# A change to a kernel

A Trainium2 kernel in raw Bass. Each change is traced through the code before it is run; then its result is given, and at the end why.

## The inputs

From the reference program:

~~~python
D_MODEL = 1024
BATCH = 1
SEQ = 256
DEPTH = 2
DEC_BATCH = 1
DEC_SEQ = 32
PAST_LEN = 256
CHUNK = 64
BLOCK = 16
GLA_HEADS = 4
GLA_DK = 48
GLA_DV = 96
GLA_GATE_RANK = 16
GLA_TAU = 16.0
HG_HEADS = 4
HG_DK = 64
HG_DV = 96
RG_WIDTH = 256
RG_BLOCKS = 4
RG_BLOCK_DIM = RG_WIDTH // RG_BLOCKS
RG_CONV = 4
RG_C = 8.0
MIX_WIDTH = GLA_HEADS * GLA_DV + HG_HEADS * HG_DV + RG_WIDTH
MEM_LEN = 256
XA_HEADS = 4
XA_DH = D_MODEL // XA_HEADS
D_FF = 2816
N_EXPERTS = 8
TOP_K = 2
N_DENSE = (DEPTH + 1) // 2
N_MOE = DEPTH // 2
EPS = 1e-6
IN_SIZES = (GLA_HEADS * GLA_DK, GLA_HEADS * GLA_DK, GLA_HEADS * GLA_DV, GLA_HEADS * GLA_DV, GLA_GATE_RANK,
            HG_HEADS * HG_DK, HG_HEADS * HG_DK, HG_HEADS * HG_DV, HG_HEADS * HG_DV,
            RG_WIDTH, RG_WIDTH)
IN_WIDTH = sum(IN_SIZES)
kernel_name = 'hymba_gla_hgrn2_rglru_stream_step'
~~~

The reference program's inputs, by name, type and shape:

~~~text
x_prompt: float32 [1, 256, 1024]
x_sample: float32 [1, 32, 1024]
state_gla: float32 [2, 1, 4, 48, 96]
state_hgrn: float32 [2, 1, 4, 64, 96]
state_rglru: float32 [2, 1, 256]
state_conv: float32 [2, 1, 3, 256]
cache_mem_k: float32 [2, 1, 256, 4, 256]
cache_mem_v: float32 [2, 1, 256, 4, 256]
mem_prompt: float32 [1, 256, 1024]
norm_mix: float32 [2, 1024]
norm_xattn: float32 [2, 1024]
norm_ffn: float32 [2, 1024]
norm_mem: float32 [2, 1024]
norm_final: float32 [1024]
w_in: float32 [2, 1024, 2960]
gla_wa2: float32 [2, 16, 192]
gla_ba: float32 [2, 192]
gla_onorm: float32 [2, 384]
hg_lb: float32 [2, 256]
hg_onorm: float32 [2, 384]
rg_conv_w: float32 [2, 4, 256]
rg_conv_b: float32 [2, 256]
rg_wr: float32 [2, 4, 64, 64]
rg_br: float32 [2, 256]
rg_wi: float32 [2, 4, 64, 64]
rg_bi: float32 [2, 256]
rg_lambda: float32 [2, 256]
w_out: float32 [2, 1024, 1024]
xa_wq: float32 [2, 1024, 1024]
xa_wk: float32 [2, 1024, 1024]
xa_wv: float32 [2, 1024, 1024]
xa_wo: float32 [2, 1024, 1024]
ffd_w1: float32 [1, 1024, 2816]
ffd_w3: float32 [1, 1024, 2816]
ffd_w2: float32 [1, 2816, 1024]
moe_router: float32 [1, 1024, 8]
moe_w1: float32 [1, 8, 1024, 2816]
moe_w3: float32 [1, 8, 1024, 2816]
moe_w2: float32 [1, 8, 2816, 1024]
~~~

## The kernel

This version passes the check below. Parts that the changes do not touch are left out, as marked.

~~~python
from contextlib import ExitStack
import numpy as np
import concourse.bass as bass
from concourse import mybir
F32 = mybir.dt.float32
F32R = mybir.dt.float32r
I32 = mybir.dt.int32
U32 = mybir.dt.uint32
ALU = mybir.AluOpType
ACT = mybir.ActivationFunctionType
AX = mybir.AxisListType
P = 128
D = 1024
KD = D // P
TP, TS = 256, 32
T = TP + TS
TILES = [(0, 128), (128, 128), (256, 32)]
LAYERS = 2
# ... lines 19 to 27 left out
STEPS = FT // 2
NE = 8
EPS = 1e-6
CH = 32
NCH = T // CH
LEVELS = [16, 8, 4, 2, 1]
C = 96
MAXR = -(-T // C)
GQ, GK, GV, GR, GA, HQ, HF, HI, HGT, RX, RGT, INW = (
    0, 192, 384, 768, 1152, 1168, 1424, 1680, 2064, 2448, 2704, 2960)
SLOT = 2048
RING = 11
DSLOTS = 3
UNITS_E = 3 * STEPS
SPLITS = 3
# ... lines 43 to 67 left out
def chunk_plan():
    plan = [("x", "V")] * 6 + [("par", "V")] * 2
    for l in range(LAYERS):
# ... lines 71 to 74 left out
        plan += [("kdt", "A")] * 3 + [("kv", "A")] * 11
        plan += [("oss", "A")] * 8
        plan += [("out", "V")] * 8
        plan += [("wq", "V")] * 8 + [("kt", "V")] * 8 + [("pt", "A")] * 6 + [("ox", "V")] * 8 + [("wo", "V")] * 8
# ... lines 79 to 85 stand in the diff
for _i, (_tag, _e) in enumerate(PLAN):
    CHUNK_NO[_tag, sum(1 for t, _ in PLAN[:_i] if t == _tag)] = _i
def emptied(tag, n):
    i = CHUNK_NO[tag, n]
    return sum(1 for _, e in PLAN[:i + 1] if e == PLAN[i][1])
def layer_program(nc, x_prompt, x_sample, state_gla, state_hgrn, state_rglru, state_conv, cache_mem_k, cache_mem_v,
                  mem_prompt, norm_mix, norm_xattn, norm_ffn, norm_mem, norm_final, w_in, gla_wa2, gla_ba,
                  gla_onorm, hg_lb, hg_onorm, rg_conv_w, rg_conv_b, rg_wr, rg_br, rg_wi, rg_bi, rg_lambda, w_out,
                  xa_wq, xa_wk, xa_wv, xa_wo, ffd_w1, ffd_w3, ffd_w2, moe_router, moe_w1, moe_w3, moe_w2,
                  y_prompt, y_sample, gla_p, hgrn_p, rglru_p, conv_p, mem_k_p, mem_v_p, gla_s, hgrn_s, rglru_s,
# ... lines 96 to 107 stand in the diff
            n = int(np.prod(dims))
            flat = base[:, off:off + n]
            if len(dims) == 1:
                return flat
            names = " ".join("abcd"[i] for i in range(len(dims)))
            return flat.rearrange(f"p ({names}) -> p {names}", **{"abcd"[i]: dims[i] for i in range(1, len(dims))})
        ring = sb("ring", [P, RING * SLOT])
        xT = sb("xT", [P, KD, T])
        hT = sb("hT", [P, KD, T])
# ... lines 117 to 120 left out
        low = sb("low", [P, 9792])
        s_init = sb("s_init", [P, PAIRS, DV])
        s_fin = sb("s_fin", [P, 2, PAIRS, DV])
        ident = sb("ident", [P, P])
# ... lines 125 to 134 left out
        small = sb("small", [P, 32])
        drv = sb("drv", [P, 64])
        att = sb("att", [P, 2, 16])
# ... lines 138 to 143 stand in the diff
        k_t = view(ring, UP + 1152, PAIRS, T)
        b_t = view(ring, UP + 2304, PAIRS, T)
# ... lines 146 to 178 left out
        htok = view(low, 0, 3, D)
        a_tok = view(low, 4608, 2, 2 * P)
# ... lines 181 to 187 stand in the diff
        gd = view(low, 8008, 3, NE)
# ... lines 189 to 201 stand in the diff
        a_lo = over("a_lo", [P, 2, 2, C], at["low"] + 4 * 8640)
        h_hi = over("h_hi", [P, KD, T], at["low"])
        xa_lo = over("xa_lo", [P, KD, T], at["hT"])
# ... lines 205 to 210 left out
        mg_hi = over("mg_hi", [P, KD, MEM], at["low"] + 4 * 7488)
        mg_lo = over("mg_lo", [P, KD, MEM], at["ring"] + 4 * (UP + 13056))
        kvw_hi = [over("kvw_hi0", [P, SLOT], at["sq"]), over("kvw_hi1", [P, SLOT], at["hT"])]
# ... lines 214 to 219 stand in the diff
        unit_in = [sem(f"unit_in{i}") for i in range(DSLOTS)]
        moe_in = [sem(f"moe_in{i}") for i in range(RING)]
# ... lines 222 to 225 left out
        const_ok = sem("const_ok")
# ... lines 227 to 230 left out
        y_stored = sem("y_stored")
        work_zeroed = sem("work_zeroed")
        chunk_ready = sem("chunk_ready")
        act_emptied = sem("act_emptied")
        dve_emptied = sem("dve_emptied")
# ... lines 236 to 247 left out
        normed = sem("normed")
# ... lines 249 to 282 left out
        msel_ready = sem("msel_ready")
        rounds_ready = sem("rounds_ready")
# ... lines 285 to 291 stand in the diff
        dw_split = sem("dw_split")
        h_hi_done = sem("h_hi_done")
# ... lines 294 to 301 left out
        w_used = sem("w_used")
        hi_done = sem("hi_done")
        lo_done = sem("lo_done")
# ... lines 305 to 308 left out
        a_turned = sem("a_turned")
        a_hi_done = sem("a_hi_done")
# ... lines 311 to 317 stand in the diff
        unit_last = []
        cn = {t: 0 for t, _ in PLAN}
# ... lines 320 to 353 left out
        NORMED = {0: 0, 3: KD, 5: 2 * KD, 6: 3 * KD}
# ... lines 355 to 376 left out
        def _(sp):
# ... lines 378 to 410 left out
            def load(it, e, u, first=False):
                kind, s = of_unit[u]
                if u >= RING or not first:
                    sp.wait_ge(lo_done, it * UNITS_E + u - RING + 1)
                elif moe_slot(u) < DSLOTS:
                    sp.wait_ge(chunk_ready, DENSE_LAST)
                else:
                    sp.wait_ge(ring_free, 1)
                dst = as_kind(ring, moe_slot(u) * SLOT, kind)
# ... lines 420 to 422 left out
                else:
                    w = moe_w3 if kind else moe_w1
                    src = w[0, bass.ds(e, 1), :, 256 * s:256 * s + 256].rearrange("e (k p) n -> p (e k) n", p=P)
                sp.dma_start(dst, src).then_inc(moe_in[moe_slot(u)], 16)
            for u in range(RING):
# ... lines 428 to 433 stand in the diff
                e = it & (NE - 1)
# ... lines 435 to 444 stand in the diff
            def link(ins):
                n_step[0] += 1
                ins.then_inc(pool_step, 1)
                pool.wait_ge(pool_step, n_step[0])
            def sum_tiles(i):
                for k in range(1, KD - 1):
# ... lines 451 to 453 left out
                    pool.tensor_tensor(sq[:, 0, :], sq[:, 0, :], sq[:, k, :], ALU.add).then_inc(sq_summed, 1)
# ... lines 455 to 458 left out
            pool.sem_inc(const_ok, 1)
            link(pool.memset(restart[:, :], 1.0))
            link(pool.memset(restart[:, :].rearrange("p (c t) -> p c t", t=CH)[:, :, 0:1], 0.0))
            link(pool.iota(iota_e[:, :, :], [[0, 3], [1, NE]], base=-NE, channel_multiplier=0,
                           allow_small_or_imprecise_dtypes=True))
            link(pool.iota(view(low, 0, CH).bitcast(I32), [[0, CH]], base=0, channel_multiplier=1))
            link(pool.iota(view(low, 64, CH).bitcast(I32), [[1, CH]], base=0, channel_multiplier=0))
# ... lines 466 to 471 stand in the diff
                for h in range(4):
                    pool.dma_start(wa2[:, l, 64 * h:64 * h + DK_G],
                                   gla_wa2[l][:, DK_G * h:DK_G * (h + 1)]).then_inc(layer_in, 16)
            for l in range(LAYERS):
                if l:
# ... lines 477 to 479 left out
                    pool.wait_ge(chunk_ready, CHUNK_NO["wo", 8 * l - 1] + 1)
# ... lines 481 to 490 left out
                pool.wait_ge(chunk_ready, CHUNK_NO[("dn", 7) if l else ("mem", 3)] + 1)
                link(pool.memset(a_full[:, :, :, :, :], 0.0))
                link(pool.memset(s_all[:, 0, :, :], 0.0))
                pool.sem_inc(work_zeroed, 1)
                pool.wait_ge(act_emptied, emptied("kv", 16 * l + 15))
# ... lines 496 to 507 left out
                sum_tiles(3 * l + 2)
            pool.wait_ge(chunk_ready, DENSE_LAST)
# ... lines 510 to 521 stand in the diff
        def _(pe):
            state = {"c": 0, "u": 0, "m": 0}
            def mm(out, lhsT, rhs, first, last):
                return nc.tensor.matmul(out, lhsT, rhs, start=first, stop=last)
            def open_bank(tag):
                c = state["c"]
                assert PLAN[c][0] == tag, (c, PLAN[c], tag)
                if c >= 4:
                    who = PLAN[c - 4][1]
                    n = sum(1 for _, e in PLAN[:c - 3] if e == who)
                    pe.wait_ge(act_emptied if who == "A" else dve_emptied, n)
                return c % 4
            def close_bank(ins):
                ins.then_inc(chunk_ready, 1)
                state["c"] += 1
# ... lines 537 to 541 left out
            def project(tag, w, m0, m, rhs, n, fresh=None):
                b = open_bank(tag)
                for k in range(KD):
                    if fresh is not None:
                        pe.wait_ge(normed, NORMED[fresh] + k + 1)
# ... lines 547 to 574 left out
            def sum_squares(i):
                tiles = range(KD)
                if i in POOLED:
                    pe.wait_ge(sq_summed, (KD - 2) * (POOLED.index(i) + 1))
                    tiles = (0, KD - 1)
                for k in tiles:
                    pe.wait_ge(squares_ready, KD * i + k + 1)
                    last = mm(ps[:, 7, 0:T], ones[:, :], sq[:, k, :], k == 0, k == KD - 1)
                last.then_inc(ssq_ready, 1)
# ... lines 584 to 598 left out
            def level(l, idx):
# ... lines 600 to 605 left out
                for c in range(NCH):
                    t0, tile, r0 = CH * c, c // 4, CH * (c % 4)
# ... lines 608 to 613 left out
            def kv_unit(j0, n):
                for j in range(j0, j0 + n):
# ... lines 616 to 618 left out
                    t0 = P * (j % 2)
                    b_ = open_bank("kv")
                    for k in range(KD):
                        last_ = split_mm(ps[:, b_, 0:256], mg_hi[:, k, t0:t0 + P], mg_lo[:, k, t0:t0 + P],
                                         wh[:, k, :], wl[:, k, :], k == 0, k == KD - 1)
                    close_bank(last_)
            for l in range(LAYERS):
# ... lines 626 to 768 left out
                def scores(t):
                    t0, rows = TILES[t]
# ... lines 771 to 779 left out
                def turn_probs(t):
                    t0, rows = TILES[t]
# ... lines 782 to 838 left out
            for t, (t0, rows) in enumerate(TILES):
                for k in range(KD):
                    if t == 0:
                        pe.wait_ge(normed, NORMED[3 * LAYERS - 1] + k + 1)
# ... lines 843 to 851 left out
            pe.wait_ge(chunk_ready, CHUNK_NO["htok", 5] + 1)
            pe.sem_inc(w_used, SPLITS)
            pe.wait_ge(msel_ready, 1)
            pe.wait_ge(const_ok, 3)
            b = open_bank("rank")
            for t in range(3):
                for t2 in range(t + 1):
                    mm(ps[:, b, NE * t:NE * t + NE], tri[:, :] if t2 == t else ones[:, :], msel[:, t2, :], t2 == 0, t2 == t)
# ... lines 860 to 865 stand in the diff
            def gather(n):
                pe.wait_ge(sel_ready, n)
# ... lines 868 to 882 stand in the diff
                    pe.wait_ge(lo_done, it * UNITS_E + u + 1)
                    off = (u % SPLITS) * SLOT
                    return as_kind(w_hi, off, kind), as_kind(w_lo, off, kind)
                def up(s):
                    for kind in range(2):
                        wh, wl = parts(kind, s)
                        for k in range(KD):
                            last_ = split_mm(ps[0:C, s % 2, 256 * kind:256 * kind + 256], hg_hi[:, k, :], hg_lo[:, k, :],
                                             wh[:, k, :], wl[:, k, :], k == 0, k == KD - 1)
                        last_.then_inc(w_used, 1)
                def turn(s):
# ... lines 894 to 896 left out
                    for j in range(2):
                        last_ = nc.tensor.transpose(ps[:, 4, C * j:C * j + C], a_tok[0:C, s % 2, P * j:P * j + P],
# ... lines 899 to 904 stand in the diff
                        for half in range(2):
                            cols_ = slice(512 * half, 512 * half + 512)
                            last_ = split_mm(ps[0:C, 2 + half, :], a_hi[:, s % 2, j, :], a_lo[:, s % 2, j, :],
                                             wh[:, j, cols_], wl[:, j, cols_], s == 0 and j == 0,
                                             s == STEPS - 1 and j == 1)
# ... lines 910 to 923 stand in the diff
                    turn(s - 1)
                    down(s - 2)
# ... lines 926 to 928 left out
                down(STEPS - 2)
                down(STEPS - 1)
# ... lines 931 to 950 stand in the diff
            def link(ins):
                st["s"] += 1
                ins.then_inc(act_step, 1)
                act.wait_ge(act_step, st["s"])
            def take(tag):
                while PLAN[st["c"]][1] != "A":
                    st["c"] += 1
                assert PLAN[st["c"]][0] == tag, (PLAN[st["c"]], tag)
                c = st["c"]
                act.wait_ge(chunk_ready, c + 1)
                st["c"] += 1
                return c % 4
            def f(out, in_, func, **kw):
                return nc.scalar.activation(out, in_, func, **kw)
            def unit_hi(count=1):
                for _ in range(count):
# ... lines 967 to 972 left out
                    f(view(hi_place(n, m), 0, unit_words(n)), slot(n, unit_words(n)), ACT.Copy).then_inc(dw_hi_done, 1)
            def norm(i, wait_tile, before={}, gains=None):
                for d in range(KD):
                    unit_hi(before.get(d, 0))
                    wait_tile(d)
                    if i in SPLIT_NORM:
                        f(h_hi[:, d, :], xT[:, d, :], ACT.Copy, scale=par[:, gains + d:gains + d + 1]
                          ).then_inc(h_hi_done, 1)
                    f(sq[:, d, :], xT[:, d, :], ACT.Square).then_inc(squares_ready, 1)
                unit_hi(before.get(KD, 0))
                act.wait_ge(ssq_ready, i + 1)
                link(f(rstd[:, :], ps[:, 7, 0:T], ACT.Ln, scale=1.0 / D, bias=epsc[:, 0:1]))
                f(rstd[:, :], rstd[:, :], ACT.Exp, scale=-0.5).then_inc(rstd_ready, 1)
# ... lines 986 to 1011 left out
            for l in range(LAYERS):
# ... lines 1013 to 1053 left out
                for i, dst in enumerate((la, it_)):
                    for j in range(2):
                        ins = f(dst[:, j, :], ps[:, 4 + 2 * i + j, 0:T], ACT.Tanh, scale=0.5,
                                bias=drv[:, (v_br, v_bi)[i] + 2 * l + j:(v_br, v_bi)[i] + 2 * l + j + 1])
# ... lines 1058 to 1060 left out
                def gate_copy(h):
                    b_ = take("gate")
# ... lines 1063 to 1070 left out
                def value_copy(n):
                    for t, (t0, rows) in enumerate(TILES):
                        b_ = take("v")
                        f(v_tok[0:rows, t, 192 * n:192 * n + 192], ps[0:rows, b_, 0:192], ACT.Copy).then_inc(act_emptied, 1)
                def kv_copy(j0, n):
                    for j in range(j0, j0 + n):
                        b_ = take("kv")
                        dst = kp if j < 8 else vp
# ... lines 1079 to 1085 left out
                for j in range(2):
                    ins = f(e_t[:, j, :], ps[:, 4 + j, 0:T], ACT.Abs, bias=par2[:, 16 + 2 * l + j:17 + 2 * l + j])
# ... lines 1088 to 1090 left out
                f(kl_t[:, 2:4, :], ql_t[:, 2:4, :], ACT.Ln).then_inc(hg_ln, 1)
                act.wait_ge(tn_ready, l + 1)
                f(la[:, :, :], la[:, :, :], ACT.Exp).then_inc(beta_ready, 1)
                def level_exp(i):
                    act.wait_ge(e_ready, 6 * l + i + 1)
                    f(e_t[:, :, :], e_t[:, :, :], ACT.Exp).then_inc(e_exp, 1)
# ... lines 1097 to 1100 left out
                f(tn[:, :, :], tn[:, :, :], ACT.Exp, scale=0.5).then_inc(beta_ready, 1)
# ... lines 1102 to 1112 left out
                f(mg_hi[:, :, :], memg[:, :, :], ACT.Copy).then_inc(mg_hi_done, 1)
# ... lines 1114 to 1117 left out
                act.wait_ge(chunk_ready, CHUNK_NO["gate", 8 * l + 7] + 1)
                unit_hi()
                act.wait_ge(kdec_ready, l + 1)
# ... lines 1121 to 1126 stand in the diff
                    f(kd_tok[0:rows, t, :], ps[0:rows, b, :], ACT.Copy).then_inc(act_emptied, 1)
                kv_copy(5, 5)
                act.wait_ge(lvl_taken, 6 * (l + 1))
                act.wait_ge(work_zeroed, l + 1)
                for blk in range(4):
                    r0 = CH * blk
                    nt = 3 if blk == 0 else 2
                    for pr in range(2):
                        for t in range(nt):
                            ins = f(a_full[r0:r0 + CH, t, :, pr, r0:r0 + CH], a_comp[r0:r0 + CH, pr, t, :, :], ACT.Copy)
                ins.then_inc(a_ready, 1)
                f(gate[0:DV, :, :], gate[0:DV, :, :], ACT.Silu).then_inc(gate_silu, 1)
                kv_copy(10, 6)
                for h in range(HEADS):
# ... lines 1141 to 1144 left out
                    f(osq[0:DV, h, :], ps[0:DV, 4 + h % 4, 0:T], ACT.Square).then_inc(osq_ready, 1)
                    f(o_t[0:DV, h, :], ps[0:DV, 4 + h % 4, 0:T], ACT.Copy).then_inc(o_taken, 1)
                for h in range(HEADS):
                    b = take("oss")
                    f(osq[0:DV, h, :], ps[0:DV, b, 0:T], ACT.Ln, scale=1.0 / DV, bias=epsc[0:DV, 0:1]).then_inc(act_emptied, 1)
                act.wait_ge(act_emptied, emptied("oss", 8 * l + 7))
                for h in range(HEADS):
                    f(osq[0:DV, h, :], osq[0:DV, h, :], ACT.Exp, scale=-0.5).then_inc(ors_ready, 1)
                norm(3 * l + 1, added("out", 8 * l), {6: 1, 8: 1}, c_xa + 8 * l)
                unit_hi(4)
                def exps(t):
# ... lines 1156 to 1159 left out
                    for h in range(4):
                        bank = (6 if t == 1 else 4) + h // 2
                        ins_ = f(prob[0:rows, t % 2, h, :], ps[0:rows, bank, MEM * (h % 2):MEM * (h % 2) + MEM], ACT.Exp,
                                 scale=1.0 / 16, bias=att[0:rows, t % 2, 4 + h:5 + h],
                                 accum_out=att[0:rows, t % 2, 8 + h:9 + h])
                    ins_.then_inc(ex_ready, 1)
                def turn_copy(t):
                    t0, rows = TILES[t]
                    for g in range(2):
                        b_ = take("pt")
# ... lines 1170 to 1182 left out
                if l == 0:
                    for step in range(STEPS):
# ... lines 1185 to 1188 left out
                        for i in (2 * step, 2 * step + 1):
                            act.wait_ge(dve_emptied, emptied("h3", i))
                            f(ff_hi[:, i, :], prod[:, i % 2, :], ACT.Copy).then_inc(ff_hi_done, 1)
            act.wait_ge(htok_zero, 1)
            for t, (t0, rows) in enumerate(TILES):
                for g in range(2):
                    b = take("htok")
                    f(htok[0:rows, t, 512 * g:512 * g + 512], ps[0:rows, b, :], ACT.Copy).then_inc(act_emptied, 1)
            act.wait_ge(gap_ready, 1)
            f(cols[:, 6:9], cols[:, 6:9], ACT.Exp).then_inc(gexp_ready, 1)
            act.wait_ge(kv_stored, 16 * 2 * LAYERS)
            def gather_hi(n):
                act.wait_ge(gathered, n)
                f(hg_hi[:, 0:5, :], ps[:, 5, 0:5 * C].rearrange("p (j m) -> p j m", m=C), ACT.Copy)
                f(hg_hi[:, 5:8, :], ps[:, 7, 0:3 * C].rearrange("p (j m) -> p j m", m=C), ACT.Copy).then_inc(hg_hi_done, 1)
            def weight_hi(it, u):
                act.wait_ge(moe_in[moe_slot(u)], it * (16 * UNITS_E // RING) + 16 * (u // RING + 1))
                act.wait_ge(w_used, it * UNITS_E + u + 1)
                f(view(w_hi, (u % SPLITS) * SLOT, SLOT), view(ring, moe_slot(u) * SLOT, SLOT),
                  ACT.Copy).then_inc(hi_done, 1)
            def expert(it, last_one):
                def silu(s):
                    act.wait_ge(w_used, it * UNITS_E + unit_of(1, s) + 1 + SPLITS)
                    f(sil[0:C, s % 2, :], ps[0:C, s % 2, 0:256], ACT.Silu).then_inc(silu_ready, 1)
                def act_hi(s):
                    act.wait_ge(a_turned, it * STEPS + s + 1)
                    f(a_hi[:, s % 2, :, :], ps[:, 4, 0:2 * C].rearrange("p (j m) -> p j m", m=C),
                      ACT.Copy).then_inc(a_hi_done, 1)
                weight_hi(it, 3)
                silu(0)
# ... lines 1219 to 1226 stand in the diff
                    weight_hi(it, 3 * s + 1)
                    silu(s)
                    weight_hi(it, 3 * s + 2)
# ... lines 1230 to 1235 left out
                act_hi(STEPS - 1)
                if not last_one:
# ... lines 1238 to 1252 stand in the diff
            V = nc.vector
            def link(ins):
                st["s"] += 1
                ins.then_inc(dve_step, 1)
                dve.wait_ge(dve_step, st["s"])
            def take(tag):
                while PLAN[st["c"]][1] != "V":
                    st["c"] += 1
                assert PLAN[st["c"]][0] == tag, (PLAN[st["c"]], tag)
                c = st["c"]
                dve.wait_ge(chunk_ready, c + 1)
                st["c"] += 1
                return c % 4
            def unit_lo(count=1):
                for _ in range(count):
# ... lines 1268 to 1271 left out
                    V.tensor_tensor(view(dw_lo, (n % DSLOTS) * SLOT, unit_words(n)), slot(n, unit_words(n)),
                                    view(hi_place(n, m), 0, unit_words(n)).bitcast(F32), ALU.subtract).then_inc(dw_split, 1)
            def add_residual(tag, before={}, split=None, scaled=False):
# ... lines 1275 to 1280 left out
                for d in range(KD):
                    unit_lo(before.get(d, 0))
                    b_ = take(tag)
# ... lines 1284 to 1293 left out
            def norm(i, gains):
                dve.wait_ge(rstd_ready, i + 1)
                for k in range(KD):
                    V.scalar_tensor_tensor(out=hT[:, k, :], in0=xT[:, k, :], scalar=par[:, gains + k:gains + k + 1],
                                           in1=rstd[:, :], op0=ALU.mult, op1=ALU.mult).then_inc(normed, 1)
# ... lines 1299 to 1314 left out
            for l in range(LAYERS):
# ... lines 1316 to 1396 left out
                for k in range(KD):
                    ins = V.tensor_scalar(memg[:, k, :], memT[:, k, :], par[:, c_mem + 8 * l + k:c_mem + 8 * l + k + 1],
# ... lines 1399 to 1401 left out
                for j in range(2):
                    c_ = v_sp + 2 * l + j
                    ins = V.tensor_scalar(la[:, j, :], la[:, j, :], drv[:, c_:c_ + 1], drv[:, c_:c_ + 1], ALU.mult, ALU.add)
# ... lines 1405 to 1408 left out
                for j in range(2):
                    c_ = 16 + 2 * l + j
                    ins = V.tensor_scalar(kl_t[:, j, :], ps[:, 4 + j, 0:T], par2[:, c_:c_ + 1], 0.0, ALU.add, ALU.min)
# ... lines 1412 to 1415 left out
                for pr in range(PAIRS):
                    ins = V.tensor_tensor_scan(out=b_t[:, pr, :], data0=restart[:, :], data1=kl_t[:, pr, :], initial=0.0,
# ... lines 1418 to 1464 left out
                for j in range(2):
# ... lines 1466 to 1468 left out
                    ins = V.tensor_tensor_scan(out=tn[:, j, TP:T], data0=la[:, j, TP:T], data1=it_[:, j, TP:T],
# ... lines 1470 to 1590 left out
            V.memset(htok[:, 2, :], 0.0).then_inc(htok_zero, 1)
# ... lines 1592 to 1595 left out
            V.sem_inc(dve_emptied, 1)
# ... lines 1597 to 1608 left out
            V.sem_inc(gap_ready, 1)
# ... lines 1610 to 1612 left out
            V.sem_inc(msel_ready, 1)
# ... lines 1614 to 1616 left out
            link(V.tensor_tensor(cols[:, 6:9], cols[:, 6:9], cols[:, 9:12], ALU.mult))
            g1 = cols[:, 9:12].rearrange("p (t e) -> p t e", e=1).to_broadcast([P, 3, NE])
            g2 = cols[:, 6:9].rearrange("p (t e) -> p t e", e=1).to_broadcast([P, 3, NE])
# ... lines 1620 to 1625 stand in the diff
            for r in range(MAXR + 1):
                link(V.tensor_scalar(posr[:, :, NE * r:NE * r + NE], tmp8[:, :, :], -1024.0 - C * r, None, ALU.add))
            link(V.tensor_reduce(cols[0:1, 16:17], ps[0:1, b, 3 * NE:4 * NE], AX.X, ALU.max))
            V.sem_inc(dve_emptied, 1)
            link(V.tensor_scalar(cols[0:1, 17:18], cols[0:1, 16:17], float(C), None, ALU.is_gt))
            for r in range(2, MAXR):
                link(V.tensor_scalar(cols[0:1, 18:19], cols[0:1, 16:17], float(C * r), None, ALU.is_gt))
                link(V.tensor_tensor(cols[0:1, 17:18], cols[0:1, 17:18], cols[0:1, 18:19], ALU.add))
# ... lines 1634 to 1659 stand in the diff
            def weight_lo(it, u):
                dve.wait_ge(hi_done, it * UNITS_E + u + 1)
                off = (u % SPLITS) * SLOT
                V.tensor_tensor(view(w_lo, off, SLOT), view(ring, moe_slot(u) * SLOT, SLOT),
                                view(w_hi, off, SLOT).bitcast(F32), ALU.subtract).then_inc(lo_done, 1)
            def expert(it, last_one):
                def multiply(s):
                    dve.wait_ge(silu_ready, it * STEPS + s + 1)
                    V.tensor_tensor(a_tok[0:C, s % 2, :], sil[0:C, s % 2, :], ps[0:C, s % 2, 256:512],
                                    ALU.mult).then_inc(act_ready, 1)
                def act_lo(s):
# ... lines 1671 to 1689 stand in the diff
                weight_lo(it, 6)
                act_lo(0)
                for s in range(2, STEPS - 1):
                    weight_lo(it, 3 * s + 1)
                    multiply(s)
# ... lines 1695 to 1700 stand in the diff
                act_lo(STEPS - 2)
                act_lo(STEPS - 1)
                if not last_one:
# ... lines 1704 to 1724 stand in the diff
        'w_out', 'xa_wq', 'xa_wk', 'xa_wv', 'xa_wo', 'ffd_w1', 'ffd_w3', 'ffd_w2', 'moe_router', 'moe_w1', 'moe_w3',
        'moe_w2']
# ... lines 1727 to 1739 left out
    for i, shape in enumerate(_OUTS):
# ... lines 1741 to 1744 left out
~~~

## The check

Each version is built for the chip and then run in the instruction-level simulator with its race detector on. The run must end, and the outputs must be finite and agree with the reference within bounds. A version can fail by a data race, a semaphore race, a deadlock, NaN or inf, wrong values, a read of memory that it has not written, or a refusal by the build. The simulator fills memory that was never written with NaN and refuses most reads of bytes that still belong to an earlier tile.

## Change 1, to the kernel above

~~~diff
--- before.py
+++ after.py
@@ -79,7 +79,7 @@
         if l == 0:
             plan += ([("h1", "V")] * 2 + [("h3", "V")] * 2) * STEPS + [("dn", "V")] * 8
     plan += [("lg", "V")] + [("htok", "A")] * 6 + [("rank", "V")]
-    plan += [("y", "V")] * 6 + [("small", "V")]
+    plan += [("xt", "A")] * 6 + [("small", "V")]
     return plan
 PLAN = chunk_plan()
 CHUNK_NO = {}
@@ -96,12 +96,13 @@
                   conv_s):
     units = dense_units()
     at = {}
+    rows_y = nc.dram_tensor("moe_rows", [2 * T + C, D], F32, kind="Internal").ap()
     with ExitStack() as ctx:
         def sb(name, shape, dt=F32):
             at[name] = (nc.sbuf_base + 31) // 32 * 32
             return ctx.enter_context(nc.sbuf_tensor(name, shape, dt))
-        def over(name, shape, offset):
-            return nc.alloc_sbuf_tensor_at(name, shape, F32R, offset=offset)
+        def over(name, shape, offset, dt=F32R):
+            return nc.alloc_sbuf_tensor_at(name, shape, dt, offset=offset)
         def sem(name):
             return ctx.enter_context(nc.semaphore(name))
         def view(base, off, *dims):
@@ -138,6 +139,7 @@
         epsc = sb("epsc", [P, 1])
         sq = sb("sq", [P, KD, T])
         more_rounds = sb("more_rounds", [1, 1], I32)
+        zrow = sb("zrow", [P, P])
         ps = ctx.enter_context(nc.psum_tensor("ps", [P, 8, 512], F32))
         UP = DSLOTS * SLOT
         q_t = view(ring, UP, PAIRS, T)
@@ -181,7 +183,14 @@
         sil = view(low, 5120, 2, 2 * P)
         y_sb = view(low, 5952, D)
         sel = view(low, 6976, 3, C)
-        selT = view(low, 7264, T)
+        tok_no = view(low, 7552, 3, NE)
+        row_no = view(low, 7576, 3, NE)
+        id_col = view(low, 7600, 3)
+        spare_row = view(low, 7604, 1)
+        row_at = view(low, 7606, 1).bitcast(U32)
+        msq_y = view(low, 7608, 3)
+        rs_y = view(low, 7612, 3)
+        ids = view(low, 7616, 3, (MAXR + 1) * NE)
         lgt = view(low, 7936, 3, NE)
         oh1 = view(low, 7960, 3, NE)
         oh2 = view(low, 7984, 3, NE)
@@ -189,13 +198,12 @@
         msel = view(low, 8032, 3, NE)
         tmp8 = view(low, 8056, 3, NE)
         cols = view(low, 8080, 40)
-        gcol = view(low, 8120, 3)
-        gs = view(low, 8124, 1)
         posr = view(low, 9248, 3, (MAXR + 1) * NE)
         tri = view(low, 9024, P)
         iota_c = view(low, 9152, C)
         ytok = view(low, 0, 3, D)
-        stage3 = view(low, 4096, P)
+        y_in = view(low, 0, 3, D)
+        stage3 = view(low, 5632, P)
         hg_hi = over("hg_hi", [P, KD, C], at["low"] + 4 * 3072)
         hg_lo = over("hg_lo", [P, KD, C], at["low"] + 4 * 3840)
         a_hi = over("a_hi", [P, 2, 2, C], at["low"] + 4 * 8256)
@@ -214,6 +222,13 @@
         dw_lo = over("dw_lo", [P, DSLOTS * SLOT], at["ring"])
         w_hi = over("w_hi", [P, SPLITS * SLOT], at["hT"])
         w_lo = over("w_lo", [P, SPLITS * SLOT], at["hT"] + 4 * SPLITS * SLOT)
+        selT = over("selT", [P, T], at["low"] + 4 * 7264)
+        y_hi = over("y_hi", [P, D], at["low"] + 4 * 3072)
+        y_lo = over("y_lo", [P, D], at["low"] + 4 * 4096)
+        acc01 = over("acc01", [P, 2, D], at["sq"], F32)
+        acc2 = over("acc2", [P, D], at["xT"], F32)
+        gain = over("gain", [P, D], at["xT"] + 4 * D, F32)
+        acc = [acc01[:, 0, :], acc01[:, 1, :], acc2[0:TS, :]]
         c_mix, c_xa, c_ff, c_mem, c_fin = 0, 16, 32, 48, 64
         c_lb, c_cb, c_br, c_bi, c_lam, c_cw, c_h0, c_c0 = 72, 76, 80, 84, 88, 92, 108, 112
         v_kA, v_kB, v_fb, v_sp, v_br, v_bi, v_ms = 0, 4, 8, 12, 16, 20, 24
@@ -285,7 +300,20 @@
         htok_zero = sem("htok_zero")
         sel_ready = sem("sel_ready")
         gathered = sem("gathered")
-        sel_used = sem("sel_used")
+        sel_turned = sem("sel_turned")
+        rows_zeroed = sem("rows_zeroed")
+        gain_in = sem("gain_in")
+        y_put = sem("y_put")
+        y_free = sem("y_free")
+        y_taken = sem("y_taken")
+        y_back = sem("y_back")
+        y1_added = sem("y1_added")
+        y_hi_done = sem("y_hi_done")
+        y_lo_done = sem("y_lo_done")
+        acc_ready = sem("acc_ready")
+        rs_step = sem("rs_step")
+        rs_ready = sem("rs_ready")
+        out_ready = sem("out_ready")
         selT_ready = sem("selT_ready")
         ring_free = sem("ring_free")
         dw_hi_done = sem("dw_hi_done")
@@ -311,7 +339,6 @@
         a_split = sem("a_split")
         y_scaled = sem("y_scaled")
         scat_ready = sem("scat_ready")
-        scat_added = sem("scat_added")
         small_ready = sem("small_ready")
         block = ctx.enter_context(nc.Block())
         by_feature = "(k p) n -> p k n"
@@ -428,6 +455,8 @@
                 load(0, 0, u, True)
             sp.wait_ge(rounds_ready, 1)
             more = sp.value_load(more_rounds[0:1, 0:1], min_val=0, max_val=MAXR - 1)
+            sp.wait_ge(chunk_ready, CHUNK_NO["xt", 5] + 1)
+            sp.dma_start(gain[:, :], norm_final.rearrange("(o d) -> o d", o=1).to_broadcast([P, D])).then_inc(gain_in, 16)
             for u in range(RING, UNITS_E):
                 load(0, 0, u, True)
             with sp.Fori(1, more * NE + NE) as it:
@@ -435,10 +464,11 @@
                 sp.lower_val(e)
                 for u in range(UNITS_E):
                     load(it, e, u)
-            sp.wait_ge(dve_emptied, emptied("y", 5))
-            sp.dma_start(y_prompt[0].rearrange("(t p) d -> p t d", p=P), ytok[:, 0:2, :]).then_inc(y_stored, 16)
-            sp.dma_start(y_sample[0], ytok[0:TS, 2, :]).then_inc(y_stored, 16)
-            sp.wait_ge(y_stored, 32)
+            for t in range(3):
+                sp.wait_ge(out_ready, t + 1)
+                dst = y_prompt[0][P * t:P * t + P, :] if t < 2 else y_sample[0]
+                sp.dma_start(dst, ytok[0:TILES[t][1], t, :]).then_inc(y_stored, 16)
+            sp.wait_ge(y_stored, 48)
         @block.gpsimd
         def _(pool):
             n_step = [0]
@@ -466,6 +496,7 @@
             link(pool.memset(wa2[:, :, :], 0.0))
             link(pool.memset(wri[:, :, :, :], 0.0))
             link(pool.memset(s_init[:, :, :], 0.0))
+            link(pool.memset(zrow[:, :], 0.0))
             pool.sem_inc(const_ok, 1)
             pool.dma_start(router[:, :, :], moe_router[0].rearrange(by_feature, p=P)).then_inc(layer_in, 16)
             for l in range(LAYERS):
@@ -510,12 +541,33 @@
             link(pool.affine_select(out=tri[:, :], in_=ones[:, :], compare_op=ALU.is_gt, fill=0.0, base=0,
                                     pattern=[[1, P]], channel_multiplier=-1))
             link(pool.iota(iota_c[:, :], [[1, C]], base=0, channel_multiplier=0, allow_small_or_imprecise_dtypes=True))
+            link(pool.iota(tok_no[:, :, :], [[P, 3], [0, NE]], base=-2 * T, channel_multiplier=1,
+                           allow_small_or_imprecise_dtypes=True))
+            link(pool.iota(spare_row[:, :], [[0, 1]], base=2 * T, channel_multiplier=1,
+                           allow_small_or_imprecise_dtypes=True))
+            link(pool.iota(row_at[:, :], [[0, 1]], base=2 * T, channel_multiplier=1))
             pool.sem_inc(const_ok, 1)
             pool.wait_ge(small_ready, 1)
             for (dst, a, n, pat) in ((rglru_p, 0, 4, "l b (k p) -> (l b k) p"), (rglru_s, 4, 4, "l b (k p) -> (l b k) p"),
                                      (conv_p, 8, 12, "l b j (k p) -> (l b j k) p"),
                                      (conv_s, 20, 12, "l b j (k p) -> (l b j k) p")):
                 pool.dma_start(dst.rearrange(pat, p=P), stage3[a:a + n, :]).then_inc(stored, 16)
+            pool.wait_ge(rows_zeroed, 16)
+            pool.wait_ge(rounds_ready, 1)
+            more = pool.value_load(more_rounds[0:1, 0:1], min_val=0, max_val=MAXR - 1)
+            with pool.Fori(0, more * NE + NE) as it:
+                pool.wait_ge(y_scaled, it + 1)
+                pool.sem_inc(y_taken, 1)
+                pool.indirect_dma_start(rows_y[:, :], bass.IndirectOffsetOnAxis(ap=row_at[0:C, 0:1], axis=0),
+                                        y_sb[0:C, :], None).then_inc(y_put, 16)
+                pool.wait_ge(y_put, it * 16 + 16)
+                pool.sem_inc(y_free, 1)
+            for i in range(2):
+                if i:
+                    pool.wait_ge(y1_added, 1)
+                pool.dma_start(y_in[:, 0:2, :], rows_y[T * i:T * i + TP, :].rearrange("(t p) d -> p t d", p=P)
+                               ).then_inc(y_back, 16)
+                pool.dma_start(y_in[0:TS, 2, :], rows_y[T * i + TP:T * i + T, :]).then_inc(y_back, 16)
             pool.wait_ge(stored, 16 * (16 * LAYERS + 4))
             pool.wait_ge(kv_stored, 16 * 2 * LAYERS)
         @block.tensor
@@ -860,6 +912,16 @@
             for t2 in range(3):
                 last = mm(ps[:, b, 3 * NE:4 * NE], ones[:, :], msel[:, t2, :], t2 == 0, t2 == 2)
             close_bank(last)
+            def turn_x(t):
+                t0, rows = TILES[t]
+                for g in range(2):
+                    b_ = open_bank("xt")
+                    for j in range(4):
+                        last_ = nc.tensor.transpose(ps[0:rows, b_, P * j:P * j + P], xT[:, 4 * g + j, t0:t0 + rows],
+                                                    ident[:, :])
+                    close_bank(last_)
+            turn_x(0)
+            turn_x(1)
             pe.wait_ge(rounds_ready, 1)
             pe.wait_ge(act_emptied, emptied("htok", 5))
             more = pe.value_load(more_rounds[0:1, 0:1], min_val=0, max_val=MAXR - 1)
@@ -868,15 +930,14 @@
                 for d in range(KD):
                     out = ps[:, 5, C * d:C * d + C] if d < 5 else ps[:, 7, C * (d - 5):C * (d - 5) + C]
                     for t in range(3):
-                        last = mm(out, htok[:, t, P * d:P * d + P], sel[:, t, :], t == 0, t == 2)
+                        mm(out, htok[:, t, P * d:P * d + P], sel[:, t, :], t == 0, t == 2)
+                for t in range(3):
+                    last = mm(ps[0:C, 6, 0:1], sel[:, t, :], id_col[:, t:t + 1], t == 0, t == 2)
                 last.then_inc(gathered, 1)
-            def scatter(n):
-                pe.wait_ge(y_scaled, n + 1)
-                for d in range(KD):
-                    if d >= 4:
-                        pe.wait_ge(scat_added, n * KD + d - 3)
-                    mm(ps[:, 4 + d % 4, 0:T], y_sb[0:C, P * d:P * d + P], selT[0:C, :], True, True).then_inc(scat_ready, 1)
             gather(1)
+            turn_x(2)
+            b = open_bank("small")
+            close_bank(nc.tensor.transpose(ps[0:32, b, 0:P], small[:, :], ident[:, :]))
             def expert(it, last_one):
                 def parts(kind, s):
                     u = unit_of(kind, s)
@@ -899,6 +960,8 @@
                                                     ident[0:C, 0:C])
                     last_.then_inc(a_turned, 1)
                 def down(s):
+                    if s == 0:
+                        pe.wait_ge(y_scaled, it + 1)
                     pe.wait_ge(a_split, it * STEPS + s + 1)
                     wh, wl = parts(2, s)
                     for j in range(2):
@@ -910,14 +973,11 @@
                     last_.then_inc(w_used, 1)
                 pe.wait_ge(hg_ready, it + 1)
                 up(0)
-                scatter(it)
                 up(1)
-                pe.wait_ge(scat_added, it * KD + KD)
-                for t in range(3):
-                    nc.tensor.transpose(ps[0:C, 6, P * t:P * t + P], sel[:, t, :], ident[:, :])
-                for t in range(3):
-                    last = mm(ps[0:C, 6, 384:385], sel[:, t, :], gcol[:, t:t + 1], t == 0, t == 2)
-                last.then_inc(sel_used, 1)
+                if last_one:
+                    for t in range(3):
+                        last = nc.tensor.transpose(ps[0:C, 6, P * t:P * t + P], sel[:, t, :], ident[:, :])
+                    last.then_inc(sel_turned, 1)
                 turn(0)
                 for s in range(2, STEPS):
                     up(s)
@@ -931,20 +991,18 @@
             with pe.Fori(0, more * NE + (NE - 1)) as it:
                 expert(it, False)
             expert(more * NE + (NE - 1), True)
-            scatter(more * NE + NE)
-            pe.wait_ge(scat_added, more * (NE * KD) + (NE + 1) * KD)
-            sum_squares(3 * LAYERS)
+            pe.wait_ge(selT_ready, 1)
+            for half in range(2):
+                pe.wait_ge(y_hi_done, half + 1)
+                for t, (t0, rows) in enumerate(TILES):
+                    mm(ps[0:rows, (0, 4, 6)[t] + half, :], selT[0:C, t0:t0 + rows], y_hi[0:C, 512 * half:512 * half + 512],
+                       True, False)
             for t, (t0, rows) in enumerate(TILES):
-                for g in range(2):
-                    b = open_bank("y")
-                    for j in range(4):
-                        if t == 0:
-                            pe.wait_ge(normed, NORMED[3 * LAYERS] + 4 * g + j + 1)
-                        last = nc.tensor.transpose(ps[0:rows, b, P * j:P * j + P], hT[:, 4 * g + j, t0:t0 + rows],
-                                                   ident[:, :])
-                    close_bank(last)
-            b = open_bank("small")
-            close_bank(nc.tensor.transpose(ps[0:32, b, 0:P], small[:, :], ident[:, :]))
+                for half in range(2):
+                    pe.wait_ge(y_lo_done, half + 1)
+                    last = mm(ps[0:rows, (0, 4, 6)[t] + half, :], selT[0:C, t0:t0 + rows],
+                              y_lo[0:C, 512 * half:512 * half + 512], False, True)
+                last.then_inc(scat_ready, 1)
         @block.scalar
         def _(act):
             st = {"c": 0, "n": 0, "s": 0, "m": 0}
@@ -1121,6 +1179,11 @@
                 f(e_t[:, :, :], b_t[:, :, :], ACT.Exp).then_inc(e_exp, 1)
                 if l:
                     act.wait_ge(kv_stored, 16 * 2 * l)
+                if l == 0:
+                    act.wait_ge(const_ok, 2)
+                    act.dma_start(rows_y[0:2 * T, :].rearrange("r d -> (r d)").rearrange("(p a n) -> p a n", p=P, n=P),
+                                  zrow[:, :].rearrange("p (a n) -> p a n", a=1).to_broadcast([P, 2 * T * D // (P * P), P])
+                                  ).then_inc(rows_zeroed, 16)
                 kv_copy(0, 5)
                 for t, (t0, rows) in enumerate(TILES):
                     b = take("kdt")
@@ -1219,8 +1282,9 @@
                 weight_hi(it, 4)
                 weight_hi(it, 5)
                 silu(1)
-                act.wait_ge(sel_used, it + 1)
-                f(selT[0:C, :], ps[0:C, 6, 0:T], ACT.Copy).then_inc(selT_ready, 1)
+                if last_one:
+                    act.wait_ge(sel_turned, 1)
+                    f(selT[0:C, :], ps[0:C, 6, 0:T], ACT.Copy).then_inc(selT_ready, 1)
                 weight_hi(it, 6)
                 act_hi(0)
                 for s in range(2, STEPS - 1):
@@ -1238,15 +1302,37 @@
                     gather_hi(it + 2)
                     for u in range(SPLITS):
                         weight_hi(it + 1, u)
-            for u in range(SPLITS):
+            def x_copy(t):
+                rows = TILES[t][1]
+                for g in range(2):
+                    b_ = take("xt")
+                    if t == 2:
+                        act.wait_ge(chunk_ready, CHUNK_NO["xt", 5] + 1)
+                    f(acc[t][:, 512 * g:512 * g + 512], ps[0:rows, b_, :], ACT.Copy).then_inc(act_emptied, 1)
+            weight_hi(0, 0)
+            x_copy(0)
+            x_copy(1)
+            for u in range(1, SPLITS):
                 weight_hi(0, u)
             act.wait_ge(rounds_ready, 1)
             more = act.value_load(more_rounds[0:1, 0:1], min_val=0, max_val=MAXR - 1)
             gather_hi(1)
+            x_copy(2)
             with act.Fori(0, more * NE + (NE - 1)) as it:
                 expert(it, False)
             expert(more * NE + (NE - 1), True)
-            norm(3 * LAYERS, lambda d: act.wait_ge(scat_added, more * (NE * KD) + NE * KD + d + 1))
+            nc.scalar.preload_act_table_set("natural_log_exp_and_others")
+            act.wait_ge(w_used, more * (NE * UNITS_E) + (NE * UNITS_E + SPLITS))
+            for half in range(2):
+                f(y_hi[0:C, 512 * half:512 * half + 512], ps[0:C, 2 + half, :], ACT.Copy).then_inc(y_hi_done, 1)
+            for t, (t0, rows) in enumerate(TILES):
+                act.wait_ge(acc_ready, t + 1)
+                f(y_sb[0:rows, :], acc[t], ACT.Square, accum_out=msq_y[0:rows, t:t + 1]).then_inc(rs_step, 1)
+                act.wait_ge(rs_step, 2 * t + 1)
+                f(rs_y[0:rows, t:t + 1], msq_y[0:rows, t:t + 1], ACT.Ln, scale=1.0 / D, bias=epsc[0:rows, 0:1]
+                  ).then_inc(rs_step, 1)
+                act.wait_ge(rs_step, 2 * t + 2)
+                f(rs_y[0:rows, t:t + 1], rs_y[0:rows, t:t + 1], ACT.Exp, scale=-0.5).then_inc(rs_ready, 1)
         @block.vector
         def _(dve):
             st = {"c": 0, "s": 0, "m": 0}
@@ -1620,6 +1706,9 @@
             link(V.tensor_tensor(gd[:, :, :], oh1, g1, ALU.mult))
             link(V.tensor_tensor(tmp8[:, :, :], oh2, g2, ALU.mult))
             link(V.tensor_tensor(gd[:, :, :], gd[:, :, :], tmp8[:, :, :], ALU.add))
+            dve.wait_ge(const_ok, 3)
+            link(V.scalar_tensor_tensor(out=row_no[:, :, :], in0=oh2, scalar=float(T), in1=tok_no[:, :, :],
+                                        op0=ALU.mult, op1=ALU.add))
             b = take("rank")
             link(V.scalar_tensor_tensor(out=tmp8[:, :, :], in0=ps[:, b, 0:3 * NE].rearrange("p (t e) -> p t e", e=NE),
                                         scalar=1024.0, in1=msel[:, :, :], op0=ALU.add, op1=ALU.mult))
@@ -1634,26 +1723,16 @@
             link(V.tensor_copy(more_rounds[0:1, 0:1], cols[0:1, 17:18]))
             V.sem_inc(rounds_ready, 1)
             more = dve.value_load(more_rounds[0:1, 0:1], min_val=0, max_val=MAXR - 1)
-            dve.wait_ge(act_emptied, emptied("htok", 5))
-            V.memset(ps[0:C, 2:4, :], 0.0)
-            V.memset(gs[0:C, :], 0.0)
-            link(V.memset(selT[0:C, :], 0.0))
             def gather_lo(n):
                 dve.wait_ge(hg_hi_done, n)
                 V.tensor_tensor(hg_lo[:, 0:5, :], ps[:, 5, 0:5 * C].rearrange("p (j m) -> p j m", m=C),
                                 hg_hi[:, 0:5, :].bitcast(F32), ALU.subtract)
                 V.tensor_tensor(hg_lo[:, 5:8, :], ps[:, 7, 0:3 * C].rearrange("p (j m) -> p j m", m=C),
                                 hg_hi[:, 5:8, :].bitcast(F32), ALU.subtract).then_inc(hg_ready, 1)
-            def scale_y(n):
+            def copy_y(n):
                 dve.wait_ge(w_used, n * UNITS_E + SPLITS)
-                V.tensor_scalar(y_sb[0:C, :], ps[0:C, 2:4, :].rearrange("p b n -> p (b n)"), gs[0:C, 0:1], None,
-                                ALU.mult).then_inc(y_scaled, 1)
-            def add_y(n):
-                for d in range(KD):
-                    dve.wait_ge(scat_ready, n * KD + d + 1)
-                    V.tensor_tensor(xT[:, d, :], xT[:, d, :], ps[:, 4 + d % 4, 0:T], ALU.add).then_inc(scat_added, 1)
-            dve.wait_ge(const_ok, 3)
-            V.tensor_copy(gcol[:, :].rearrange("p (t e) -> p t e", e=1), gd[:, :, 0:1])
+                V.tensor_copy(y_sb[0:C, :], ps[0:C, 2:4, :].rearrange("p b n -> p (b n)")).then_inc(y_scaled, 1)
+            V.tensor_tensor(id_col[:, :].rearrange("p (t e) -> p t e", e=1), row_no[:, :, 0:1], posr[:, :, 0:1], ALU.subtract)
             for t in range(3):
                 ins = V.tensor_scalar(sel[:, t, :], iota_c[:, :], posr[:, t, 0:1], None, ALU.is_equal)
             ins.then_inc(sel_ready, 1)
@@ -1671,19 +1750,17 @@
                     dve.wait_ge(a_hi_done, it * STEPS + s + 1)
                     V.tensor_tensor(a_lo[:, s % 2, :, :], ps[:, 4, 0:2 * C].rearrange("p (j m) -> p j m", m=C),
                                     a_hi[:, s % 2, :, :].bitcast(F32), ALU.subtract).then_inc(a_split, 1)
-                scale_y(it)
+                copy_y(it)
                 weight_lo(it, 2)
-                add_y(it)
                 weight_lo(it, 3)
                 multiply(0)
                 weight_lo(it, 4)
                 weight_lo(it, 5)
                 multiply(1)
-                dve.wait_ge(selT_ready, it + 1)
-                V.tensor_copy(gs[0:C, :], ps[0:C, 6, 384:385])
                 if not last_one:
-                    e = dve.snap((it + 1) & (NE - 1), min_val=0, max_val=NE - 1)
-                    V.tensor_copy(gcol[:, :].rearrange("p (t e) -> p t e", e=1), gd[:, :, bass.ds(e, 1)])
+                    dve.wait_ge(y_free, it + 1)
+                    V.tensor_scalar(row_at[0:C, :], ps[0:C, 6, 0:1], spare_row[0:C, 0:1], None, ALU.add)
+                    V.tensor_copy(id_col[:, :].rearrange("p (t e) -> p t e", e=1), ids[:, :, bass.ds(it + 1, 1)])
                     for t in range(3):
                         ins = V.tensor_scalar(sel[:, t, :], iota_c[:, :], posr[:, t, bass.ds(it + 1, 1)], None, ALU.is_equal)
                     ins.then_inc(sel_ready, 1)
@@ -1695,6 +1772,8 @@
                     weight_lo(it, 3 * s + 2)
                     act_lo(s - 1)
                     weight_lo(it, 3 * s + 3)
+                    if last_one and s in (4, 8):
+                        add_back(s // 4 - 1)
                 weight_lo(it, UNITS_E - 2)
                 multiply(STEPS - 1)
                 weight_lo(it, UNITS_E - 1)
@@ -1704,21 +1783,43 @@
                     gather_lo(it + 2)
                     for u in range(SPLITS - 1):
                         weight_lo(it + 1, u)
+            def add_back(i):
+                dve.wait_ge(y_back, 32 * (i + 1))
+                for t, (t0, rows) in enumerate(TILES):
+                    if i:
+                        dve.wait_ge(y1_added, 1)
+                    ins = V.scalar_tensor_tensor(out=acc[t], in0=y_in[0:rows, t, :], scalar=cols[0:rows, 9 - 3 * i + t:10 - 3 * i + t],
+                                                 in1=acc[t], op0=ALU.mult, op1=ALU.add)
+                if i == 0:
+                    ins.then_inc(y1_added, 1)
+                else:
+                    link(ins)
+            for r in range(MAXR + 1):
+                V.tensor_tensor(ids[:, :, NE * r:NE * r + NE], row_no[:, :, :], posr[:, :, NE * r:NE * r + NE], ALU.subtract)
             weight_lo(0, 0)
             weight_lo(0, 1)
             gather_lo(1)
+            b = take("small")
+            V.tensor_copy(stage3[0:32, :], ps[0:32, b, 0:P]).then_inc(small_ready, 1)
+            dve.wait_ge(act_emptied, emptied("xt", 5))
             with dve.Fori(0, more * NE + (NE - 1)) as it:
                 expert(it, False)
             expert(more * NE + (NE - 1), True)
-            scale_y(more * NE + NE)
-            add_y(more * NE + NE)
-            norm(3 * LAYERS, c_fin)
+            for half in range(2):
+                dve.wait_ge(y_hi_done, half + 1)
+                V.tensor_tensor(y_lo[0:C, 512 * half:512 * half + 512], ps[0:C, 2 + half, :],
+                                y_hi[0:C, 512 * half:512 * half + 512].bitcast(F32), ALU.subtract).then_inc(y_lo_done, 1)
             for t, (t0, rows) in enumerate(TILES):
-                for g in range(2):
-                    b = take("y")
-                    V.tensor_copy(ytok[0:rows, t, 512 * g:512 * g + 512], ps[0:rows, b, :]).then_inc(dve_emptied, 1)
-            b = take("small")
-            V.tensor_copy(stage3[0:32, :], ps[0:32, b, 0:P]).then_inc(small_ready, 1)
+                b = (0, 4, 6)[t]
+                dve.wait_ge(scat_ready, t + 1)
+                V.scalar_tensor_tensor(out=acc[t], in0=ps[0:rows, b:b + 2, :].rearrange("p b n -> p (b n)"),
+                                       scalar=gd[0:rows, t, NE - 1:NE], in1=acc[t], op0=ALU.mult, op1=ALU.add
+                                       ).then_inc(acc_ready, 1)
+            dve.wait_ge(gain_in, 16)
+            for t, (t0, rows) in enumerate(TILES):
+                dve.wait_ge(rs_ready, t + 1)
+                V.scalar_tensor_tensor(out=ytok[0:rows, t, :], in0=acc[t], scalar=rs_y[0:rows, t:t + 1], in1=gain[0:rows, :],
+                                       op0=ALU.mult, op1=ALU.mult).then_inc(out_ready, 1)
 _INS = ['x_prompt', 'x_sample', 'state_gla', 'state_hgrn', 'state_rglru', 'state_conv', 'cache_mem_k', 'cache_mem_v',
         'mem_prompt', 'norm_mix', 'norm_xattn', 'norm_ffn', 'norm_mem', 'norm_final', 'w_in', 'gla_wa2', 'gla_ba',
         'gla_onorm', 'hg_lb', 'hg_onorm', 'rg_conv_w', 'rg_conv_b', 'rg_wr', 'rg_br', 'rg_wi', 'rg_bi', 'rg_lambda',
~~~

### Trace

1. The diff, hunk by hunk.
- `PLAN`: `("y","V")*6` becomes `("xt","A")*6`, before `small`.
- DRAM `moe_rows` [672, 1024]; `over` takes a dtype.
- `zrow` [P, P] in SBUF.
- `low` views: `tok_no`, `row_no`, `id_col`, `spare_row`, `row_at`, `msq_y`, `rs_y`, `ids`, `y_in`, `stage3`.
- Overlays: `selT`, `y_hi`, `y_lo`, `acc01` on `sq`, `acc2` and `gain` on `xT`.
- Semaphores: fourteen new, `sel_used` and `scat_added` removed.
- SP: loads `gain` and makes three stores.
- Pool: zeroes `zrow`, makes iotas, scatters `y_sb` once per trip, reads the rows back.
- PE: `turn_x`, row ids in bank 6, `small` moved before the experts, scatter only at the end.
- ACT: zeroing DMA, `x_copy`, final `y_hi` and statistics.
- DVE: `row_no`, `ids`, `copy_y`, `row_at`, `add_back`, `small` copy, final sums.

2. Layout of `low`, in words. T=288, C=96, MAXR=3. `sel` is 6976..7264, `selT` ..7552, `tok_no` ..7576, `row_no` ..7600, `id_col` ..7603, `spare_row` 7604, `row_at` 7606, `msq_y` 7608..7611, `rs_y` 7612..7615, `ids` 7616..7712. `lgt` starts at 7936. `stage3` is 5632..5760, between `sil` and `y_sb` at 5952. No two of these collide. `acc01` takes 2048 of the 2304 words of `sq`; `acc2` and `gain` take 2048 of `xT`.

3. Do the row numbers come out right? `tok_no` = 128t + p - 576, and `row_no` adds 288 for the second choice. The id is row - 576 - m where `posr` equals m, so adding `spare_row` = 576 + m gives the row. An empty slot gives 576 + m, at most 671, inside 672 rows. Small integers in fp32 are exact. Closed.

4. Which trip carries which rows? `copy_y(it)` copies expert it-1's result. At trip 0 it copies old bank contents and `row_at` still holds the iota value 576 + p, so they land in spare rows never read back. `row_at` is rewritten after `dve.wait_ge(y_free, it + 1)`. With N = 8 the Pool loop makes 8 trips and there are 8 `copy_y` calls, 7 in the loop and one in the peeled expert. The last expert goes through `selT` and is weighted by `gd[..., NE-1]`. Its earlier rounds are in the rows. No row is missed or counted twice.

5. `down(0)` overwrites banks 2 and 3 that `copy_y` reads. `if s == 0: pe.wait_ge(y_scaled, it + 1)` orders it. `copy_y` also refills `y_sb` read by the previous scatter; the `y_free` wait in the preceding trip closes that.

6. `y_in` covers `htok`. The Pool loads it after the last `y_scaled`, which follows `w_used` of expert N-2's last `down`. The DVE's `gather_lo(it + 2)` came before too, so the last gather had already read `htok`. The readback DMAs are issued after `pool.wait_ge(y_put, it * 16 + 16)`, matching the Trainium skill's DMA page: only the full increment means that the data landed. `y_back` reaches 32, then 64 only after `y1_added`. Closed.

7. `acc2` and `gain` overwrite `xT`. Both `act.wait_ge(chunk_ready, CHUNK_NO["xt", 5] + 1)` and SP's equal wait come after the final transpose of `xT`. `x_copy(0)` writes `sq` after chunks that follow the last norm. Closed.

8. Banks 0-3 around the start of the experts. PE order: `turn_x(0)`, `turn_x(1)`, `gather(1)`, `turn_x(2)`, `small`, then expert 0 with `wait_ge(hg_ready, 1)` and `up(0)`. Let `rank` be chunk r mod 4. Then xt0..xt5 are in r+1, r+2, r+3, r, r+1, r+2, and `small` is in r+3. `open_bank("xt")` for xt4 and xt5 waits for xt0 and xt1, and `small` waits for xt2. These waits are sound for the plan itself. `up(0)` writes `ps[0:C, 0, ...]` with no `open_bank`. What keeps it from bank 0 while a late chunk is still being read?

9. The waits before `up(0)`. `parts` waits `lo_done` for its unit. The pacing (`silu(0)` between `weight_hi(it, 3)` and `weight_hi(it, 4)`, needing `unit_of(1, s) + 1 + SPLITS`) puts units 0 and 1 in `up(0)`, so `lo_done >= 2`. The DVE does `weight_lo(0, 0)`, `weight_lo(0, 1)`, `gather_lo(1)`, and only afterwards `take("small")`, its copy, and `dve.wait_ge(act_emptied, emptied("xt", 5))`. ACT does `gather_hi(1)` and only afterwards `x_copy(2)`. So `hg_ready` = 1 and `lo_done` = 2 can both hold with xt4, xt5 and `small` unread. `up(1)` uses units 2 and 3, whose `weight_lo` follows the DVE wait, so bank 1 is protected; bank 0 is not. xt3 is safe, because `x_copy(1)` precedes `weight_hi(0, 1)`.

10. Which chunk is in bank 0? It is harmless only if r = 0 (bank 0 holds xt3). Count: prefix 8, printed per-layer part 3+11+8+8+8+8+6+8+8 = 68, dense part 4·11+8 = 52 with STEPS 11 (IN: D_FF 2816/256), then `lg` and six `htok` = 7. So rank's index is 203 plus the left-out chunks of lines 71 to 74 in both layers. r = 0 needs that left-out sum odd. A part common to both layers counts twice and is even. The only layer-dependent part hinted at is `mem`, named up to index 3, four chunks. The deciding lines are left out, but every printed sign gives an even sum, so r is 1 or 3.

11. With r = 3, xt4 is in bank 0: ACT's `x_copy(2)` read of `ps[0:rows, b_, :]` is unordered with PE's `up(0)` write. With r = 1, `small` is in bank 0: DVE's `V.tensor_copy(stage3[0:32, :], ps[0:32, b, 0:P])` is unordered with the same write. r = 2 would put xt5 there, racing too. The Trainium skill's PSUM page says that two engines at one bank and quadrant at once raise a collision, and nothing arbitrates. Partitions 0-31 are shared in each case.

12. Remaining places. The final `y_hi` waits for all `w_used`, and the scatter's banks 0, 1, 4 to 7 are past their readers: `silu`, `multiply` and the `a_turned` chain are finished before the last `down`, and bank 6's `selT` copy is waited by `selT_ready`. No wait cycle appears: SP's xt5 wait depends only on ACT steps with units already loaded. `add_back` is defined before the call that runs it.

13. Ranking. The one fault is `up(0)` of expert 0 writing bank 0 without waiting for the reader of xt4, xt5 or `small`. It precedes every output, and no printed wait orders it unless `rank` falls on bank 0, which the parity makes unlikely. The forecast is a data race on a PSUM bank.

Verdict before the run: it fails with a data race (chance of passing: 23 in 100).

### Result

The version failed with a data race.

~~~text
PsumBankConflict: PSUM bank conflict (core 0): PE WRITE(ps) and the earlier Activation READ(ps) both use PSUM bank 0, partitions 0-31, and nothing orders them: the earlier instruction is Activation instruction #549 and engine PE is only synchronized with Activation instructions through #548.
Prior Instruction I-9831 : ACT Activation wait:S[chunk_ready]>=290 out=[dt.float32@acc2_73_set:[[1024, 32], [1, 512]]] in=[dt.float32@ps_set:[[4096, 32], [1, 512]], 0, 1, 0] func=ActivationFunctionType.Copy  update:S[act_emptied]++1
Current Instruction I-7028 :  PE Matmult wait:S[lo_done]>=R[PE_tmp_7025] out=[dt.float32@ps_set:[[4096, 96], [1, 256]]] in=[dt.float32r@w_hi_67_set:[[6144, 128], [1, 256]], dt.float32r@hg_hi_49_set:[[768, 128], [1, 96]]] start_tensor_calc=True stop_tensor_calc=False tile_size=(128, 128) tile_position=(0, 0) 
~~~

## Trying a fix

Steps 9 to 11 found it. The reader, Activation #549 with `chunk_ready>=290`, is xt4's copy to `acc2`; PE's `lo_done` matmul is `up(0)`. Thus xt4 is chunk 288, bank 0. PE must wait for `emptied("xt", 5)`, also guarding xt5; `small` is in bank 2, behind `y_scaled`.

~~~diff
--- before.py
+++ after.py
@@ -939,4 +939,5 @@
             b = open_bank("small")
             close_bank(nc.tensor.transpose(ps[0:32, b, 0:P], small[:, :], ident[:, :]))
+            pe.wait_ge(act_emptied, emptied("xt", 5))
             def expert(it, last_one):
                 def parts(kind, s):
~~~

The wait precedes every expert matmul, so both reads by `x_copy(2)` end before banks 0 and 1 are rewritten. It should not deadlock: ACT needs only `gather(1)`, the xt chunks and the first weight units, and PE has issued its part by then. `small` is read before `copy_y(0)`, whose `y_scaled` guards `down(0)`. The remaining risk is a later fault hidden by this one, in the row scatter, the broadcast zeroing or the final sums. Chance of passing: 77 in 100.

The patched version passed the check.

The pass confirms that PE's wait for the last `xt` copy closes the reported pair; the patched version was not run on a chip. It cures the fault and gives up only the overlap of `x_copy(2)` with `up(0)`. No other printed place needs the same mend. The forecast's "ACT needs only `gather(1)`, the xt chunks and the first weight units" leaves out `rounds_ready`, which DVE raises earlier.

## Why change 1 failed

A direct write to a PSUM bank needs an order after the bank's last reader on another engine, where the two share a quadrant of 32 partitions. The rule comes from the message and from the Trainium skill's PSUM page: a PE write and a ScalarE read in one bank and quadrant at the same time are an error, and the read mostly gets wrong data. In the starting kernel no `xt` chunk stood there, and PE's wait on `emptied("htok", 5)` covered the last ACT-emptied chunks. On a chip, harm would need the two to overlap or PE to come first.

The trace in hindsight. The decisive step is 9, which found that `hg_ready` and two `lo_done` increments can arrive before `x_copy(2)`. Step 10's printed total recounts to 203. The message puts `rank` at chunk 283, so the left-out chunks number 80, even as guessed, and `rank` is in bank 3. That step rested on left-out lines, and the result settles it in favour of xt4, the case named first in step 11. Xt5 is in bank 1, guarded as step 9 says, though its unit numbers depend on the left-out `unit_of`. In step 12 the word "only" is wrong: SP's wait for xt5 also depends on PE's `gather(1)`, which waits for `sel_ready` from DVE. Step 12's conclusion that there is no wait cycle stands. In step 13, "precedes every output" is too strong: ACT waits for `kv_stored` at `16 * 2 * LAYERS` before its part of the experts, so the stores counted there have ended before `up(0)`.

To carry over. When chunks of a rotating PSUM plan are moved in front of code that writes banks directly, without `open_bank`, check for each bank that the direct writer waits, itself or through a chain, for the last chunk's reader, where the two share a quadrant.
